# A change to a kernel

A Trainium2 kernel in raw Bass. Each change is traced through the code before it is run; then its result is given, and at the end why.

## The inputs

From the reference program:

~~~python
D_MODEL = 1024
BATCH = 1
SEQ = 512
DEPTH = 1
N_MIXERS = 4
QBLOCK = 128
NORM_EPS = 1e-6
NEG_BIG = -1e30
F32 = jnp.float32
DA_HEADS = 8
DA_HEAD_DIM = 64
DA_IN_WIDTH = 3 * DA_HEADS * 2 * DA_HEAD_DIM
NSA_HEADS = 16
NSA_KV_GROUPS = 2
NSA_HEAD_DIM = 64
NSA_QBLOCK = 64
CMP_BLOCK = 32
CMP_STRIDE = 16
CMP_HIDDEN = 256
SEL_BLOCK = 64
N_SELECT = 8
WINDOW = 512
NSA_IN_WIDTH = NSA_HEADS * NSA_HEAD_DIM + 6 * NSA_KV_GROUPS * NSA_HEAD_DIM + 3 * NSA_HEADS
GDN_HEADS = 8
GDN_HEAD_DIM = 128
GDN_CHUNK = 64
GDN_IN_WIDTH = 4 * GDN_HEADS * GDN_HEAD_DIM + 2 * GDN_HEADS
CONV_WIDTH = 4
LRU_WIDTH = D_MODEL
LRU_BLOCKS = 4
LRU_C = 8.0
N_GROUPS = 4
EXPERTS_PER_GROUP = 4
N_EXPERTS = N_GROUPS * EXPERTS_PER_GROUP
TOP_K_IN_GROUP = 2
D_EXPERT = 512
CTX_LEN = 256
GRID_W = 64
F_WIDTH = D_MODEL // 2
F_GROUPS = 4
F_GROUP_DIM = F_WIDTH // F_GROUPS
HEAD_DIM = 64
NA_WIDTH = D_MODEL - F_WIDTH
NA_HEADS = NA_WIDTH // HEAD_DIM
MIX_WIDTH = F_WIDTH + NA_WIDTH
WIN_ROWS_MAX = 8
def setup_inputs(seed=0):
    out = dict(first_inputs(seed))
    for name, value in second_inputs(seed + 1).items():
        if name != "x":
            out[name + "_2"] = value
    return out
def setup_inputs(seed=0):
    import zlib
    import numpy as np
    out = dict(_drawn_inputs(seed))
    spreads = {}
    factors = {'norm_ffn': 2.993,
     'da_q_norm': 4.668,
     'da_k_norm': 3.983,
     'da_lambda_q1': 2.874,
     'da_lambda_k2': 7.724,
     'da_subln': 3.412,
     'moe_b_group': 4.564,
     'moe_b_router': 8.0,
     'ctx_2': 2.855,
     'norm_g_2': 7.559,
     'b_ada_2': 3.702,
     'q_norm_g_2': 8.0,
     'k_norm_g_2': 8.0,
     'rel_bias_2': 40.174}
    for name, (base, spread) in spreads.items():
        noise = np.random.default_rng([zlib.crc32(name.encode()), seed]).standard_normal(out[name].shape)
        drawn = base * np.exp(spread * noise) if base else spread * noise
        out[name] = jnp.asarray(drawn.astype(out[name].dtype))
    for name, factor in factors.items():
        out[name] = (out[name] * factor).astype(out[name].dtype)
    return out
~~~

## The kernel

This version passes the check below. Parts that the changes do not touch are left out, as marked.

~~~python
from contextlib import ExitStack
import numpy as np
import concourse.bass as bass
from concourse import mybir
ALU = mybir.AluOpType
ACT = mybir.ActivationFunctionType
AX = mybir.AxisListType
F32 = mybir.dt.float32
I32 = mybir.dt.int32
U32 = mybir.dt.uint32
P = 128
SEQ, D = 512, 1024
TT = SEQ // P
# ... lines 14 to 17 left out
CH = 512
# ... lines 19 to 22 left out
EXPERTS = GROUPS * PER_GROUP
# ... lines 24 to 26 left out
PASSES = 3
QUADS = EXPERTS // 4
SETS = QUADS * PASSES
SPILL = 10
ROWS = (SETS + SPILL) * P
# ... lines 32 to 44 left out
SLOTS = 6
# ... lines 46 to 59 left out
def attention_steps(s):
    todo = []
    pair, second = divmod(s, 2)
    if s < V_STEPS:
        todo.append(("v", 3 * pair + second))
    if s < TT * HEADS:
        todo.append(("scores", s))
    if 1 <= s <= TT * HEADS:
        todo.append(("pd", s - 1))
    if 2 <= s < TT * HEADS + 2:
        todo.append(("pdT", s - 2))
    if 16 <= s < TT * HEADS + 16:
        todo.append(("w_out", s - 16))
    if 3 <= s < TT * HEADS + 3:
        todo.append(("pv", s - 3))
    if s < V_STEPS and second:
        todo.append(("v", 3 * pair + 2))
    for name, at in (("o_raw0", 6), ("o_raw1", 10), ("o_mean", 11), ("o_norm", 12), ("oT", 14),
                     ("x_add0", 19), ("x_add1", 23)):
        t, rest = divmod(s - at, HEADS)
        if 0 <= t < TT and rest == 0:
            todo.append((name, t))
    if s == HEADS * TT + 5:
        todo.append(("ctx", 0))
    if HEADS * TT + 7 <= s < HEADS * TT + 11:
        todo.append(("cxT", s - HEADS * TT - 7))
    if s == HEADS * TT + 8:
        todo.append(("norm2", 0))
    if HEADS * TT + 11 <= s < HEADS * TT + 15:
        todo.append(("xT2", s - HEADS * TT - 11))
    return todo
ATTENTION_STEPS = HEADS * TT + 16
def moe_steps():
    todo = [("x", 0)]
# ... lines 94 to 104 stand in the diff
        if q < QUADS - 1:
            todo.append(("x", c + 2))
    return todo
# ... lines 108 to 111 left out
    return W_MOE + 12 * q + 4 * m + r
PROJ2 = ([("ck", t) for t in range(CT)]
         + [(part, t) for part in ("k", "v", "q") for t in range(TT)] + [("u", t) for t in (0, 2, 1, 3)]
# ... lines 115 to 120 stand in the diff
OUT_AT = [10, 12, 14, 16]
EVEN, ODD = FREQ // 2 + 1, FREQ // 2
def mixer_steps(s):
    todo = []
    if s < PAIRS:
        todo.append(("scores", s))
    if s in FOURIER_AT:
        todo.append(("fourier", FOURIER_AT.index(s)))
    if s in OUT_AT:
        todo.append(("out_f", OUT_AT.index(s)))
    if 2 <= s < PAIRS + 2:
        todo.append(("pv", s - 2))
    for name, at in (("diag", 4), ("gate", 5)):
        c, late = divmod(s - at, 4)
        if 0 <= c < TT and late == 0:
            todo.append((name, c))
    if 1 <= s <= PAIRS:
        todo.append(("pT", s - 1))
    return todo
MIXER_STEPS = PAIRS + 2
def build(nc, ctx, A, out):
    def sb(name, shape, dt=F32):
        return ctx.enter_context(nc.sbuf_tensor(name, shape, dt))
    def sem(name):
        return ctx.enter_context(nc.semaphore(name))
    x = sb("x", [P, TT, D])
    buf_a = sb("buf_a", [P, 4096])
    buf_b = sb("buf_b", [P, 4096])
    buf_c = sb("buf_c", [P, 4096])
    buf_d = sb("buf_d", [P, 4096])
    ring = sb("ring", [P, SLOTS, 4096])
# ... lines 152 to 154 left out
    o_sb = sb("o_sb", [P, D])
    ident = sb("ident", [P, P])
# ... lines 157 to 184 left out
    r_b = sb("r_b", [P, TT, 4])
    r_c = sb("r_c", [P, TT, 4])
    r_m = sb("r_m", [P, 6, TT])
    picks = sb("picks", [P, 2, TT, EXPERTS])
    sel_pad = sb("sel_pad", [P, 2 * TT + 1, EXPERTS])
    row_96 = sb("row_96", [P, EXPERTS])
    set_from = sb("set_from", [P, SETS + 1])
    set_f = sb("set_f", [P, 2 * TT])
    slot_f = sb("slot_f", [P, 2 * TT])
    full_tiles = sb("full_tiles", [P, 4, EXPERTS])
    weight = sb("weight", [P, 2, TT])
    row_f = sb("row_f", [P, 2, TT])
    iota16 = sb("iota16", [P, 16])
    prio = sb("prio", [P, 4])
    row_i = sb("row_i", [P, 2, TT], I32)
    tok_i = sb("tok_i", [P, TT], I32)
    spill_i = sb("spill_i", [P, SPILL + 1], I32)
    place_f = sb("place_f", [P, 2, TT])
    tok_f = sb("tok_f", [P, TT])
    idx = sb("idx", [P, SETS + 1], I32)
# ... lines 205 to 214 left out
    ada_rows = s_buf[:, 0]
    cond_pad = o_sb[:, 0:KD * 32].rearrange("p (k n) -> p k n", n=32)
    fold = o_sb[:, KD * 32:KD * 32 + 32]
# ... lines 218 to 223 stand in the diff
    in_set = s_buf[:, 0, 1, 256:256 + 2 * TT * (SETS + 1)].rearrange("p (i s) -> p i s", i=2 * TT)
    set_pick = s_buf[:, 1, 1, 0:2 * TT * SETS].rearrange("p (i s) -> p i s", i=2 * TT)
    slot_pick = pd[:, :, :].rearrange("p a (b n) -> p (a b) n", n=P)
# ... lines 227 to 230 left out
    hT = buf_b[:, :].rearrange("p (k n) -> p k n", k=KD)
    oT = hT
    qT = buf_c[:, :].rearrange("p (h n) -> p h n", h=HEADS)
    kT = buf_d[:, :].rearrange("p (h n) -> p h n", h=HEADS)
    xs2 = buf_c[:, :].rearrange("p (t d) -> p t d", t=TT)
    xT2 = buf_a[:, :].rearrange("p (k n) -> p k n", k=KD)
    xgT = buf_a[:, :].rearrange("p (b k n) -> p b k n", b=4, k=KD)
    xg = buf_b[:, 0:2048].rearrange("p (b d) -> p b d", b=2)
    y_sb = buf_b[:, 2048:4096].rearrange("p (b d) -> p b d", b=2)
    sg = buf_c[:, 0:1536].rearrange("p (b f) -> p b f", b=3)
    hidT = buf_c[:, 1536:3072].rearrange("p (b f) -> p b f", b=3)
    hid = buf_c[:, 3072:4096].rearrange("p (b f) -> p b f", b=2)
    yg = buf_c[:, :].rearrange("p (b d) -> p b d", b=4)
    gate_diag = o_sb[:].rearrange("p (k n) -> p k n", k=KD)
    rden_diag = o_sb[:].rearrange("p (h g n) -> p h g n", h=2, g=4)
    q2T = buf_c[:, 0:2048].rearrange("p (g n) -> p g n", g=4)
    k2T = buf_c[:, 2048:4096].rearrange("p (g n) -> p g n", g=4)
    cx = buf_d[:, 0:2048].rearrange("p (t d) -> p t d", t=CT)
    cxT = buf_d[:, 2048:4096].rearrange("p (k n) -> p k n", k=KD)
    u = buf_d[:, 0:2048].rearrange("p (t n) -> p t n", t=TT)
    yT = u
    fgT = buf_d[:, 2048:4096].rearrange("p (f n) -> p f n", f=4)
# ... lines 253 to 256 left out
    ckT = ring[:, 1, 0:1024].rearrange("p (g n) -> p g n", g=4)
    cv = ring[:, 1, 1024:2048].rearrange("p (t n) -> p t n", t=CT)
    cv_kept = buf_d[:, 0:1024].rearrange("p (t n) -> p t n", t=CT)
    ngT = ring[:, 1, 2048:4096].rearrange("p (f n) -> p f n", f=4)
    rel = ring[:, 2, 0:8 * 8 * REL_W].rearrange("p (r h n) -> p r h n", r=8, h=8)
    bias = [ring[:, 3, 0:2048], ring[:, 3, 2048:4096], ring[:, 5, 2048:4096]]
    seqT = ring[:, 2, 0:2048].rearrange("p (g n) -> p g n", g=4)
    sin_part = ring[:, 2, 2048:2048 + 4 * 384].rearrange("p (g n) -> p g n", g=4)
    dft_in = ring[:, 4, 0:4 * FREQ].rearrange("p (a k n) -> p a k n", a=2, k=2)
    dft = ring[:, 4, 2048:3072].rearrange("p (k o n) -> p k o n", k=2, o=2)
    xn_d = nc.dram_tensor("xn_d", (SEQ, D), F32).ap()
    ids_d = nc.dram_tensor("ids_d", (ROWS, 1), I32).ap()
    y_d = nc.dram_tensor("y_d", (ROWS, D), F32).ap()
# ... lines 270 to 274 left out
    full = {c: [sem(f"{c}_full{i}") for i in range(2)] for c in ("sc", "tp", "mm")}
    free = {c: [sem(f"{c}_free{i}") for i in range(2)] for c in ("sc", "tp", "mm")}
    bufs = {"sc": SC, "tp": TP, "mm": MM}
    turn = {}
    count = {"sc": 0, "tp": 0, "mm": 0}
    def book(c, *key):
        turn[(c, *key)] = count[c]
        count[c] += 1
# ... lines 283 to 325 left out
    for name, m in moe_steps():
# ... lines 327 to 329 left out
        elif name in ("gate", "up"):
            book("mm", name, m)
        elif name == "hid":
# ... lines 333 to 338 stand in the diff
            book("tp", "x3T", 1)
        if x3_tile_in(*item) is not None:
# ... lines 341 to 345 left out
    for s in range(MIXER_STEPS):
        for name, m in mixer_steps(s):
# ... lines 348 to 358 left out
            elif name == "gate":
# ... lines 360 to 367 left out
    def buf(c, n):
        return bufs[c][n % 2]
    def claim(eng, c, n, more=0):
        if n >= 2:
            eng.wait_ge(free[c][n % 2], more + n // 2)
    def filled(eng, c, n, more=0):
        eng.wait_ge(full[c][n % 2], more + (n // 2 + 1))
    def drained(eng, c, n, more=0):
        eng.wait_ge(free[c][n % 2], more + (n // 2 + 1))
    def fill(ins, c, n):
        ins.then_inc(full[c][n % 2], 1)
    def drain(ins, c, n):
        ins.then_inc(free[c][n % 2], 1)
# ... lines 381 to 405 left out
    rows_ready = sem("rows_ready")
    y_zeroed = sem("y_zeroed")
    xn_stored, ids_zeroed, ids_stored = sem("xn_stored"), sem("ids_zeroed"), sem("ids_stored")
    iota_ready = sem("iota_ready")
    pick_ready = sem("pick_ready")
    xg_ready = [sem(f"xg_ready{b}") for b in range(2)]
# ... lines 412 to 417 stand in the diff
    spill_w, spill_idx, spill_x, spill_y = sem("spill_w"), sem("spill_idx"), sem("spill_x"), sem("spill_y")
    second_loaded = sem("second_loaded")
# ... lines 420 to 442 left out
    def spill_count(eng):
        eng.wait_ge(spill_ready, 1)
        return eng.value_load(spill_i[0:1, SPILL:SPILL + 1], min_val=0, max_val=SPILL)
    block = ctx.enter_context(nc.Block())
    @block.sync
    def _(sp):
        def load(i, src, k=KD):
            dst = ring[:, i % SLOTS, :].rearrange("p (k n) -> p k n", k=k)
# ... lines 451 to 509 left out
        for i in [0, 1, 2, 4, 5, 3, *range(SLOTS, len(order))]:
# ... lines 511 to 517 left out
            elif i == 2:
                sp.wait_ge(y_zeroed, 16)
# ... lines 520 to 537 left out
        def load2(name, src, k=KD, n=512):
            i, _ = slot_of[name]
            sp.dma_start(ring[:, i, 0:k * n].rearrange("p (k n) -> p k n", k=k), src).then_inc(w_landed[i], 16)
# ... lines 541 to 581 left out
    def _(pe):
        mm, transpose = nc.tensor.matmul, nc.tensor.transpose
# ... lines 584 to 782 left out
        def gate_or_up(m, s):
# ... lines 784 to 795 left out
            fill(last, "mm", n)
        def hid_transposes(s):
            drained(pe, "mm", turn["mm", "up", s])
            n = turn["tp", "hid", s]
            claim(pe, "tp", n)
            transposes(n, [hid[:, s % 2, g * P:(g + 1) * P] for g in range(FC)])
        def down(s):
            n = turn["sc", "down", s]
            claim(pe, "sc", n)
            drained(pe, "tp", turn["tp", "hid", s])
# ... lines 806 to 815 left out
            fill(last, "sc", n)
        for name, s in moe_steps():
            if name == "x":
                x_transposes(s)
            elif name == "gate":
                gate_or_up(0, s)
            elif name == "up":
                gate_or_up(1, s)
            elif name == "hid":
# ... lines 825 to 830 stand in the diff
                drained(pe, "tp", turn["tp", "hid", s])
                drained(pe, "sc", turn["sc", "down", s])
            pe.sem_inc(spill_pe, 1)
            with pe.Fori(0, SPILL) as o:
                with pe.If(spills > o):
                    pe.wait_ge(spill_act, 3 * o + 1)
                    pe.wait_ge(spill_x, 16 * o + 16)
                    for g in range(KD):
                        last = transpose(TP[g // 4][:, g % 4 * P:(g % 4 + 1) * P], xg[:, 0, g * P:(g + 1) * P], ident[:])
# ... lines 840 to 842 left out
                    for m, w in enumerate((ring[:, 1, :], ring[:, 2, :])):
# ... lines 844 to 848 left out
                    for g in range(FC):
                        last = transpose(TP[0][:, g * P:(g + 1) * P], hid[:, 0, g * P:(g + 1) * P], ident[:])
# ... lines 851 to 853 left out
                    for m in range(2):
                        for f in range(FC):
                            last = mm(SC[1][:, m, :], hidT[:, 0, f * P:(f + 1) * P],
                                      ring[:, 1, f * D + m * CH:f * D + (m + 1) * CH], start=(f == 0), stop=(f == FC - 1))
                    last.then_inc(spill_pe, 1)
            pe.wait_ge(spills_done, 1)
        def chunk2(name, k=KD, n=512):
            i, landings = slot_of[name]
            pe.wait_ge(w_landed[i], landings)
            return ring[:, i, 0:k * n].rearrange("p (k n) -> p k n", k=k)
        def x3_transposes(t):
            pe.wait_ge(xs3_ready, t + 1)
            for b in range(2):
# ... lines 867 to 872 stand in the diff
            if (what, t) == ("k", 0):
                x3_transposes(0)
            claim(pe, "mm", n)
            w = chunk2(source[what])
            for k in range(KD):
                tile = slice(t * P, (t + 1) * P)
                if what == "k" and k % 4 == 0:
                    drained(pe, "tp", turn["tp", "x3T", 2 * t + k // 4])
                if what == "ck":
                    left, right = cxT[:, k, tile], w[:, k, :]
                elif what in ("ng", "fg"):
                    left, right = w[:, k, tile], x3T[:, k, :]
                else:
                    left, right = x3T[:, k, tile], w[:, k, :]
# ... lines 887 to 892 stand in the diff
                drained(pe, "mm", turn["mm", *QK2[j]])
                n = turn["tp", "qkT2", j]
                claim(pe, "tp", n)
                transposes(n, [pd[:, j % 2, g * P:(g + 1) * P] for g in range(4)])
        def out_products(n, t, first):
            claim(pe, "sc", n)
# ... lines 899 to 903 left out
            fill(last, "sc", n)
        drained(pe, "tp", turn["tp", "qkT2", len(QK2) - 2])
        drained(pe, "tp", turn["tp", "qkT2", len(QK2) - 1])
        for s in range(MIXER_STEPS):
            for name, m in mixer_steps(s):
                c, g = divmod(m, 4)
                if name == "scores":
                    n = turn["sc", "scores2", m]
                    claim(pe, "sc", n)
# ... lines 913 to 918 left out
                    fill(last, "sc", n)
                elif name == "fourier":
                    n = turn["sc", "fourier", m]
                    claim(pe, "sc", n)
# ... lines 923 to 992 left out
    def _(act):
        S = nc.scalar
# ... lines 995 to 1003 left out
        def v_copy(i):
# ... lines 1005 to 1007 left out
            drain(S.copy(v[:, t, (c - QK_CHUNKS) * CH:(c - QK_CHUNKS + 1) * CH], buf("mm", n)), "mm", n)
        for i in range(UNITS_FIRST):
# ... lines 1010 to 1032 left out
            if i in ADA_ROWS_AFTER:
# ... lines 1034 to 1038 left out
                drain(S.copy(ada_rows[:, c % 2, :], buf("tp", n)), "tp", n)
# ... lines 1040 to 1045 left out
        for s in range(ATTENTION_STEPS):
            for name, m in attention_steps(s):
# ... lines 1048 to 1057 left out
                elif name == "pdT":
                    n = turn["tp", "pdT", m]
                    filled(act, "tp", n)
                    drain(S.copy(pT[:, m % 2, 0:(t + 1) * P], buf("tp", n)[:, 0:(t + 1) * P]), "tp", n)
# ... lines 1062 to 1091 left out
                elif name == "xT2":
                    n = turn["tp", "xT2", 2 * m]
                    filled(act, "tp", n)
                    drain(S.copy(xT2[:, 2 * m, 0:LAST], buf("tp", n)[:, 0:LAST]), "tp", n)
# ... lines 1096 to 1098 left out
        drain(S.copy(xT2[:, 0:4, LAST:SEQ], buf("tp", n).rearrange("p (k n) -> p k n", k=4)), "tp", n)
        n = turn["mm", "router_T"]
        filled(act, "mm", n)
        drain(S.copy(logit_T, buf("mm", n)[0:20, :]), "mm", n)
# ... lines 1103 to 1106 left out
        for c in range(2):
            n = turn["mm", "g_x", c]
            filled(act, "mm", n)
            drain(S.copy(g_x[:, c * 512:(c + 1) * 512], buf("mm", n)), "mm", n)
        n = turn["sc", "cv"]
        filled(act, "sc", n)
        drain(S.copy(cv_kept, buf("sc", n)), "sc", n)
        def y_copy(s):
            n = turn["sc", "down", s]
            filled(act, "sc", n)
            if s >= 2:
# ... lines 1118 to 1123 stand in the diff
                n = turn["mm", "gate", s]
                filled(act, "mm", n)
                if s >= PASSES:
                    drained(act, "mm", turn["mm", "up", s - PASSES])
                ins = S.activation(sg[:, s % 3, :], buf("mm", n), ACT.Silu)
                drain(ins, "mm", n)
            elif name == "hid":
                n = turn["tp", "hid", s]
                filled(act, "tp", n)
# ... lines 1133 to 1138 stand in the diff
            act.sem_inc(spill_y, 16)
            act.sem_inc(spill_act, 1)
            with act.Fori(0, SPILL) as o:
                with act.If(spills > o):
# ... lines 1143 to 1145 left out
                    S.copy(hidT[:, 0, :], TP[0]).then_inc(spill_act, 1)
                    act.wait_ge(spill_pe, 4 * o + 5)
                    act.wait_ge(spill_y, 16 * o + 16)
                    S.copy(y_sb[:, 0, :].rearrange("p (m n) -> p m n", m=2), SC[1]).then_inc(spill_act, 1)
                    act.wait_ge(spill_act, 3 * o + 4)
                    act.dma_start(y_d[bass.ds(o * P + SETS * P, P), :], y_sb[:, 0, :]).then_inc(spill_y, 16)
        act.sem_inc(spills_done, 1)
        drained(act, "sc", turn["sc", "cv"])
        S.copy(cv, cv_kept).then_inc(cv_moved, 1)
# ... lines 1155 to 1161 left out
        def norm3_squares(t):
            act.wait_ge(x2_ready, t + 1)
            if t >= 2:
                act.wait_ge(ssq_ready, 8 + t - 1)
            S.activation(s_buf[:, t % 2].rearrange("p a n -> p (a n)"), x[:, t, :], ACT.Square,
                         accum_out=ssq[:, t:t + 1]).then_inc(ssq_ready, 1)
        def x3_scaled(t):
            n = turn["tp", "x3T", 2 * t]
            filled(act, "tp", n)
            for k in range(4):
                last = S.activation(x3T[:, k, t * P:(t + 1) * P], buf("tp", n)[:, k * P:(k + 1) * P], ACT.Identity,
                                    bias=mod_sh[:, 0, k:k + 1], scale=mod_g[:, 0, k:k + 1])
# ... lines 1174 to 1185 stand in the diff
            if (what, t) in QK2:
                qk_squares(QK2.index((what, t)))
            else:
                filled(act, "mm", n)
                if what == "v":
                    if t >= 2:
                        act.wait_ge(v_stored[t % 2], 16)
                    drain(S.copy(o_sb[:, (t % 2) * 512:(t % 2 + 1) * 512], buf("mm", n)), "mm", n)
                    drained(act, "mm", n)
                    act.dma_start(v_d[t * P:(t + 1) * P, :], o_sb[:, (t % 2) * 512:(t % 2 + 1) * 512]).then_inc(v_stored[t % 2], 16)
                elif what == "u":
                    if t < 2:
                        drain(S.copy(u[:, t, :], buf("mm", n)), "mm", n)
                else:
                    dst = ngT if what == "ng" else fgT
                    drain(S.activation(dst[:, t, :], buf("mm", n), ACT.Silu), "mm", n)
            if i >= 1 and PROJ2[i - 1] in QK2:
                j = QK2.index(PROJ2[i - 1])
                what, t = QK2[j]
                n = turn["tp", "qkT2", j]
                filled(act, "tp", n)
                if what == "q":
# ... lines 1208 to 1212 left out
                else:
                    dst = ckT if what == "ck" else k2T
                    drain(S.activation(dst[:, :, t * P:(t + 1) * P], buf("tp", n).rearrange("p (g n) -> p g n", g=4),
                                       ACT.Copy, scale=qk_gain2[:, 1:2]), "tp", n)
        for s in range(MIXER_STEPS):
            for name, m in mixer_steps(s):
# ... lines 1219 to 1228 left out
                elif name == "fourier" and m < 4:
# ... lines 1230 to 1233 left out
                    if m < 2:
                        drain(S.copy(seqT[:, 2 * m:2 * m + 2, :], buf("sc", n)), "sc", n)
                    else:
                        S.copy(sin_part[:, 2 * (m - 2):2 * (m - 2) + 2, :], buf("sc", n)[:, :, 128:512]).then_inc(sin_ready, 1)
                elif name == "pT":
                    for hh in range(2):
                        n = turn["tp", "pT2", 2 * m + hh]
                        filled(act, "tp", n)
                        drain(S.copy(pT[:, hh, :], buf("tp", n)), "tp", n)
    @block.vector
    def _(dve):
        V = nc.vector
        links = [0]
        def link(ins):
            links[0] += 1
            ins.then_inc(dve_done, 1)
            dve.wait_ge(dve_done, links[0])
        def norm1(t):
            dve.wait_ge(ssq_ready, t + 1)
            V.tensor_scalar(ms[:, t:t + 1], ssq[:, t:t + 1], 1.0 / D, EPS, ALU.mult, ALU.add).then_inc(ms_ready, 1)
# ... lines 1254 to 1264 left out
        V.tensor_reduce(fold, ident[:].rearrange("p (j b) -> p b j", b=32), AX.X, ALU.add).then_inc(fold_ready, 1)
# ... lines 1266 to 1308 left out
        V.scalar_tensor_tensor(out=mod_g[:], in0=mod_g[:], scalar=1.0, in1=norm_g[:].unsqueeze(1).to_broadcast([P, 2, KD]),
                               op0=ALU.add, op1=ALU.mult).then_inc(mod_ready, 1)
# ... lines 1311 to 1315 left out
        V.tensor_tensor(w_rt[:], w_rt[:], gain2[:].unsqueeze(2).to_broadcast([P, KD, 20]), ALU.mult).then_inc(w_rt_ready, 1)
# ... lines 1317 to 1322 left out
        def norm2(tiles):
            for t in tiles:
                dve.wait_ge(ssq_ready, 4 + t + 1)
                V.tensor_scalar(ms[:, 4 + t:5 + t], ssq[:, 4 + t:5 + t], 1.0 / D, EPS, ALU.mult, ALU.add).then_inc(ms_ready, 1)
# ... lines 1327 to 1331 left out
        for s in range(ATTENTION_STEPS):
            for name, m in attention_steps(s):
# ... lines 1334 to 1342 left out
                        last = V.tensor_tensor_reduce(out=s_buf[:, b, c, 0:w], in0=buf("sc", n)[:, c, 0:w],
                                                      in1=dist[:, 512 - w:512], scale=-2.0 ** -(h + 1), scalar=3.0e38,
                                                      op0=ALU.add, op1=ALU.min, accum_out=nmx[:, b, c:c + 1])
# ... lines 1346 to 1356 left out
                elif name in ("o_raw0", "o_raw1"):
# ... lines 1358 to 1362 left out
                    drain(V.tensor_tensor(o_sb[:, g * 512:(g + 1) * 512].rearrange("p (h e) -> p h e", h=4),
# ... lines 1364 to 1375 left out
                elif name in ("x_add0", "x_add1"):
# ... lines 1377 to 1379 left out
                    xt = x[:, m, c * CH:(c + 1) * CH]
                    drain(V.tensor_tensor(xt, xt, buf("mm", n), ALU.add), "mm", n)
                elif name == "ctx":
                    for t in range(CT):
                        dve.wait_ge(c_ssq_ready, t + 1)
                        V.tensor_scalar(cssq[:, 1, t:t + 1], cssq[:, 0, t:t + 1], 1.0 / D, EPS, ALU.mult, ALU.add).then_inc(c_ms_ready, 1)
# ... lines 1386 to 1388 left out
                elif name == "norm2":
# ... lines 1390 to 1392 left out
                    V.tensor_tensor(gate_diag, ident[:].unsqueeze(1).to_broadcast([P, KD, P]),
                                    gate_col[:].unsqueeze(2).to_broadcast([P, KD, P]), ALU.mult).then_inc(gate_ready, 1)
# ... lines 1395 to 1406 left out
        drain(V.tensor_tensor(logit[:], buf("mm", n)[:, 0:TT * 20].rearrange("p (t e) -> p t e", t=TT),
                              b_rt[:].unsqueeze(1).to_broadcast([P, TT, 20]), ALU.add), "mm", n)
# ... lines 1409 to 1428 left out
        link(V.scalar_tensor_tensor(out=in_group[:], in0=e_pick[:, 0], scalar=-4.0, in1=in_group[:],
                                    op0=ALU.mult, op1=ALU.add))
# ... lines 1431 to 1437 left out
        V.tensor_tensor(sel[:], picks[:, 0], picks[:, 1], ALU.add).then_inc(sel_ready, 1)
# ... lines 1439 to 1446 left out
        drain(V.tensor_copy(place, buf("mm", n)[:, 0:(TT + 1) * 16].rearrange("p (t e) -> p t e", e=16)), "mm", n)
# ... lines 1448 to 1454 left out
        link(V.tensor_tensor(in_set, at_row.unsqueeze(2).to_broadcast([P, 2 * TT, SETS + 1]),
                             set_from[:].unsqueeze(1).to_broadcast([P, 2 * TT, SETS + 1]), ALU.is_ge))
        V.tensor_tensor(set_pick, in_set[:, :, 0:SETS], in_set[:, :, 1:SETS + 1], ALU.subtract)
        link(V.tensor_reduce(set_f[:], in_set[:, :, 1:SETS + 1], AX.X, ALU.add))
        link(V.scalar_tensor_tensor(out=slot_f[:], in0=set_f[:], scalar=-float(P), in1=at_row,
                                    op0=ALU.mult, op1=ALU.add))
        dve.wait_ge(iota_ready, 1)
        for i in range(2 * TT):
            c, t = divmod(i, TT)
            V.tensor_scalar(slot_pick[:, i, :], slots_iota, slot_f[:, i:i + 1], tok_f[:, t:t + 1],
                            ALU.is_equal, ALU.mult).then_inc(pick_ready, 1)
        n = turn["mm", "ids"]
        filled(dve, "mm", n)
        drain(V.tensor_copy(idx[:, 0:SETS], buf("mm", n)[:, 0:SETS]), "mm", n)
# ... lines 1469 to 1475 left out
        before = s_buf[:, 0, 0, 0:SPILL * EXPERTS].rearrange("p (o e) -> p o e", o=SPILL)
        spill_f = s_buf[:, 0, 1, 0:SPILL + 1]
        link(V.tensor_tensor(before, upto.unsqueeze(1).to_broadcast([P, SPILL, EXPERTS]),
                             iota16[:, 0:SPILL].unsqueeze(2).to_broadcast([P, SPILL, EXPERTS]), ALU.is_le))
        V.tensor_reduce(spill_f[:, 0:SPILL], before, AX.X, ALU.add)
        link(V.tensor_copy(spill_f[:, SPILL:SPILL + 1], upto[:, EXPERTS - 1:EXPERTS]))
# ... lines 1482 to 1485 left out
        link(V.tensor_scalar(spill_base, spill_base, float(P), float(SETS * P - CAP), ALU.mult, ALU.add))
        link(V.tensor_tensor(step_back, row_96[:], spill_base, ALU.subtract))
        link(V.tensor_scalar(r_a[:], place[:, 0:TT, :], float(CAP), None, ALU.is_lt))
        link(V.tensor_tensor(r_a[:], r_a[:], step_back.unsqueeze(1).to_broadcast([P, TT, EXPERTS]), ALU.mult))
        link(V.tensor_tensor(r_a[:], r_a[:], spill_base.unsqueeze(1).to_broadcast([P, TT, EXPERTS]), ALU.add))
        link(V.tensor_tensor(r_a[:], r_a[:], place[:, 0:TT, :], ALU.add))
# ... lines 1492 to 1498 stand in the diff
                filled(dve, "tp", n)
                drain(V.tensor_tensor(xgT[:, s % 4, 4 * half_row:4 * half_row + 4, :],
                                      buf("tp", n).rearrange("p (k n) -> p k n", k=4),
                                      gain2[:, 4 * half_row:4 * half_row + 4].unsqueeze(2).to_broadcast([P, 4, P]),
                                      ALU.mult), "tp", n)
        def by_row(ap):
            return ap.rearrange("p (q k) -> p q k", k=FC)
# ... lines 1506 to 1511 stand in the diff
                filled(dve, "mm", n)
                if s >= 2:
                    filled(dve, "tp", turn["tp", "hid", s - 2])
                drain(V.tensor_tensor(hid[:, s % 2, :].rearrange("p (k q) -> p q k", k=FC), by_row(sg[:, s % 3, :]),
                                      by_row(buf("mm", n)), ALU.mult), "mm", n)
        spills = spill_count(dve)
        with dve.If(spills > 0):
            with dve.Fori(0, SPILL) as o:
                with dve.If(spills > o):
                    dve.wait_ge(spill_pe, 4 * o + 2)
                    for half_row in range(2):
                        last = V.tensor_tensor(xgT[:, 0, 4 * half_row:4 * half_row + 4, :],
                                               TP[half_row].rearrange("p (k n) -> p k n", k=4),
                                               gain2[:, 4 * half_row:4 * half_row + 4].unsqueeze(2).to_broadcast([P, 4, P]),
                                               ALU.mult)
                    last.then_inc(spill_dve, 1)
# ... lines 1528 to 1541 stand in the diff
            V.tensor_scalar(ms[:, t:t + 1], ssq[:, t:t + 1], 1.0 / D, EPS, ALU.mult, ALU.add).then_inc(ms_ready, 1)
        def norm3(t):
            dve.wait_ge(rstd_ready, 8 + t + 1)
            V.tensor_scalar(xs3[:, t, :], x[:, t, :], rstd[:, t:t + 1], None, ALU.mult).then_inc(xs3_ready, 1)
        def x3_scaled(t):
            n = turn["tp", "x3T", 2 * t + 1]
            filled(dve, "tp", n)
            for k in range(4, KD):
                last = V.tensor_scalar(x3T[:, k, t * P:(t + 1) * P], buf("tp", n)[:, (k - 4) * P:(k - 3) * P],
                                       mod_g[:, 0, k:k + 1], mod_sh[:, 0, k:k + 1], ALU.mult, ALU.add)
            drain(last, "tp", n)
        def qk_norm(j):
            b = j % 2
            dve.wait_ge(sq_ready, qk_from + j + 1)
            link(V.tensor_reduce(qk_st[:, b, 0, :], pT[:, b, :].rearrange("p (g d) -> p g d", d=DH), AX.X, ALU.add))
            V.tensor_scalar(qk_st[:, b, 1, :], qk_st[:, b, 0, :], 1.0 / DH, EPS, ALU.mult, ALU.add).then_inc(qk_ms_ready, 1)
            dve.wait_ge(qk_rstd_ready, qk_from + j + 1)
            n = turn["mm", *QK2[j]]
            filled(dve, "mm", n)
            if j >= 2:
                filled(dve, "tp", turn["tp", "qkT2", j - 2])
# ... lines 1563 to 1581 stand in the diff
            tile = x3_tile_in(*QK2[j])
            if tile is not None:
                x3_scaled(tile)
            qk_norm(j)
# ... lines 1586 to 1589 left out
            V.tensor_tensor(u[:, 2 + k, :], u[:, k, :], buf("mm", n), ALU.subtract)
            drain(V.tensor_tensor(u[:, k, :], u[:, k, :], buf("mm", n), ALU.add), "mm", n)
# ... lines 1592 to 1602 left out
            drain(V.tensor_tensor(y[:, :, 257:512:2], odd[:, :, ::-1], sin_odd[:, :, ::-1], ALU.subtract), "sc", n)
        def gate_and_add(n, t, gated, signal):
            filled(dve, "sc", n)
            drain(V.tensor_tensor(gated.rearrange("p (a n) -> p a n", a=2), buf("sc", n),
                                  g_x[:].rearrange("p (a n) -> p a n", a=2), ALU.mult), "sc", n)
            drained(dve, "sc", n)
            V.tensor_tensor(x[:, t, :], x[:, t, :], gated, ALU.add).then_inc(signal, 1)
        for s in range(MIXER_STEPS):
            for name, m in mixer_steps(s):
# ... lines 1612 to 1616 left out
                    link(V.tensor_reduce(den[:, m % 2, :], buf("sc", n)[:, :, 256:512], AX.X, ALU.min))
# ... lines 1618 to 1629 left out
                    drain(V.tensor_tensor(mixT[:, 2 * (m - 4):2 * (m - 4) + 2, :], buf("sc", n),
                                          fgT[:, 2 * (m - 4):2 * (m - 4) + 2, :], ALU.mult), "sc", n)
# ... lines 1632 to 1643 left out
                elif name == "gate":
# ... lines 1645 to 1653 left out
                    ins = V.tensor_tensor(grid(mixT[:, 4:8, :]), back(buf("mm", n_o)), scaled, ALU.mult)
                    ins.then_inc(mix_ready, 1)
# ... lines 1656 to 1662 left out
    def _(pool):
        G = nc.gpsimd
        links = [0]
        def link(ins):
            links[0] += 1
            ins.then_inc(pool_done, 1)
            pool.wait_ge(pool_done, links[0])
        link(G.memset(half[:], -0.5))
        link(G.memset(ones[:], 1.0))
        G.affine_select(out=ident[:], in_=ones[:], compare_op=ALU.is_equal, fill=0.0, base=0,
# ... lines 1673 to 1681 left out
        G.memset(o_sb[:, 0:KD * 32], 0.0)
        link(G.iota(dist, pattern=[[1, 512]], base=P - 512, channel_multiplier=-1,
                    allow_small_or_imprecise_dtypes=True))
        G.affine_select(out=dist, in_=dist, compare_op=ALU.is_ge, fill=-BIG, base=512 - P,
                        pattern=[[-1, 512]], channel_multiplier=1).then_inc(pool_consts, 1)
        G.affine_select(out=tri[:], in_=ones[:], compare_op=ALU.is_gt, fill=0.0, base=0,
# ... lines 1688 to 1691 left out
        G.iota(set_from[:], pattern=[[P, SETS + 1]], base=0, channel_multiplier=0, allow_small_or_imprecise_dtypes=True)
# ... lines 1693 to 1697 left out
        pool.dma_start(ids_d.rearrange("(p c) a -> p (c a)", p=P), zeros[:, 0:ROWS // P].bitcast(I32)).then_inc(ids_zeroed, 16)
        for i in range(QK_CHUNKS * TT):
            pool.wait_ge(qk_ms_ready, i + 1)
            power(qk_st[:, i % 2, 2, :], qk_st[:, i % 2, 1, :], 8, qk_rstd_ready)
        filled(pool, "tp", turn["tp", "ada_rows", 4])
        link(G.memset(ring[:, 0, 0:D], 0.0))
        pool.dma_start(y_d[SETS * P:ROWS, :].rearrange("(p s) n -> p s n", p=P),
                       ring[:, 0, 0:D].unsqueeze(1).to_broadcast([P, SPILL, D])).then_inc(y_zeroed, 16)
        for t in range(TT):
            pool.wait_ge(o_ms_ready, t + 1)
            power(o_st[:, 2, :], o_st[:, 1, :], 8, o_rstd_ready)
        for t in range(CT):
            pool.wait_ge(c_ms_ready, t + 1)
            power(cssq[:, 2, t:t + 1], cssq[:, 1, t:t + 1], 1, c_rstd_ready)
        for tiles in (range(TT - 1), [TT - 1]):
# ... lines 1713 to 1715 left out
            if len(tiles) > 1:
                G.iota(slots_iota, pattern=[[1, P]], base=0, channel_multiplier=0,
# ... lines 1718 to 1723 left out
        for s in range(SETS):
            if s >= 2:
                filled(pool, "tp", turn["tp", "x", s - 2, 1])
            pool.indirect_dma_start(out=xg[:, s % 2, :], out_offset=None, in_=xn_d,
                                    in_offset=bass.IndirectOffsetOnAxis(ap=idx[:, s:s + 1], axis=0)
                                    ).then_inc(xg_ready[s % 2], 16)
        pool.wait_ge(rows_ready, 1)
        pool.wait_ge(ids_zeroed, 16)
        spills = spill_count(pool)
        with pool.If(spills > 0):
            for c in range(2):
                for t in range(TT):
                    pool.indirect_dma_start(out=ids_d, out_offset=bass.IndirectOffsetOnAxis(ap=row_i[:, c, t:t + 1], axis=0),
                                            in_=tok_i[:, t:t + 1], in_offset=None).then_inc(ids_stored, 16)
            pool.wait_ge(ids_stored, 8 * 16)
        for o in range(SPILL):
            with pool.If(spills > o):
                pool.wait_ge(spill_pe, 4 * o + 1)
                pool.dma_start(idx[:, SETS:SETS + 1], ids_d[(SETS + o) * P:(SETS + o + 1) * P, :]).then_inc(spill_idx, 16)
                pool.wait_ge(spill_idx, 16 * (o + 1))
                pool.indirect_dma_start(out=xg[:, 0, :], out_offset=None, in_=xn_d,
                                        in_offset=bass.IndirectOffsetOnAxis(ap=idx[:, SETS:SETS + 1], axis=0)
                                        ).then_inc(spill_x, 16)
# ... lines 1747 to 1756 stand in the diff
                                        in_offset=bass.IndirectOffsetOnAxis(ap=row_i[:, c, t:t + 1], axis=0)
                                        ).then_inc(yg_ready[i % 4], 16)
        def norm3_power(t):
            pool.wait_ge(ms_ready, 8 + t + 1)
            power(rstd[:, t:t + 1], ms[:, t:t + 1], 1, rstd_ready)
# ... lines 1762 to 1776 stand in the diff
                            mask[:, i, :].unsqueeze(1).unsqueeze(1).to_broadcast([P, ROWS_G, H2, KC]),
                            rel[:, :, :, shift:shift + KC], ALU.subtract).then_inc(bias_ready, 1)
        for j in range(CT, len(QK2)):
# ... lines 1780 to 1834 left out
~~~

## The check

Each version is built for the chip and then run in the instruction-level simulator with its race detector on. The run must end, and the outputs must be finite and agree with the reference within bounds. A version can fail by a data race, a semaphore race, a deadlock, NaN or inf, wrong values, a read of memory that it has not written, or a refusal by the build. The simulator fills memory that was never written with NaN and refuses most reads of bytes that still belong to an earlier tile.

## Change 1, to the kernel above

~~~diff
--- before.py
+++ after.py
@@ -94,11 +94,14 @@
     for q in range(QUADS):
         a, b, c = (PASSES * q + p for p in range(PASSES))
         if q == 0:
-            todo += [("gate", a), ("x", b), ("gate", b), ("x", c), ("gate", c)]
+            todo += [("gate", a), ("x", b), ("gate", b), ("x", c), ("gate", c), ("picks", 0)]
         else:
             todo += [("gate", a), ("x", c), ("gate", b), ("gate", c)]
         todo += [("up", a), ("up", b), ("hid", a), ("up", c)]
-        todo += [("hid", b), ("down", a), ("hid", c), ("down", b)]
+        todo += [("hid", b), ("down", a)]
+        if q == 0:
+            todo.append(("last_T", 0))
+        todo += [("hid", c), ("down", b)]
         if q < QUADS - 1:
             todo.append(("x", c + 1))
         todo.append(("down", c))
@@ -115,6 +118,8 @@
          + [(part, t) for part in ("ng", "fg") for t in range(TT)])
 QK2 = [item for item in PROJ2 if item[0] in ("ck", "k", "q")]
 PAIRS = TT * H2 // 2
+def last_rows_in(what, t, k):
+    return 2 * t + k // 4 if what == "ck" and k % 4 == 3 else None
 def x3_tile_in(what, t):
     return t + 1 if what == "k" and t < TT - 1 else None
 FOURIER_AT = [0, 1, 3, 4, 6, 8]
@@ -218,6 +223,9 @@
     zeros = s_buf[:, 1, 1, P:2 * P]
     sel = sel_pad[:, TT:2 * TT, :]
     logit_T = pT[0:20, 0, :]
+    last_pick = o_sb[:, 0:512]
+    kept = r_c[:, 0:2, :].rearrange("p c t -> p (c t)")
+    w_last = r_b[:, 0:2, :].rearrange("p c t -> p (c t)")
     slots_iota = s_buf[:, 1, 0, 0:P]
     place = s_buf[:, 0, 0, 384:384 + (TT + 1) * EXPERTS].rearrange("p (t e) -> p t e", e=EXPERTS)
     r_d = s_buf[:, 0, 0, 256:384].rearrange("p (c t e) -> p c t e", c=2, t=TT)
@@ -333,6 +341,10 @@
             book("tp", "hid", m)
         elif name == "down":
             book("sc", "down", m)
+        elif name == "last_T":
+            book("mm", "last_T")
+    for t in range(TT):
+        book("sc", "last", t)
     for i, item in enumerate(PROJ2):
         if item == ("k", 0):
             book("tp", "x3T", 0)
@@ -412,6 +424,9 @@
     y_stored = [sem(f"y_stored{b}") for b in range(2)]
     yg_ready = [sem(f"yg_ready{i}") for i in range(8)]
     x2_ready = sem("x2_ready")
+    yg_used = sem("yg_used")
+    last_ready = sem("last_ready")
+    y_last_ready = sem("y_last_ready")
     out_stored = sem("out_stored")
     spill_ready = sem("spill_ready")
     spill_pe, spill_dve, spill_act = sem("spill_pe"), sem("spill_dve"), sem("spill_act")
@@ -825,6 +840,15 @@
                 hid_transposes(s)
             elif name == "down":
                 down(s)
+            elif name == "last_T":
+                n = turn["mm", "last_T"]
+                claim(pe, "mm", n)
+                for i in range(2 * TT):
+                    c, t = i % 2, i // 2
+                    pe.wait_ge(last_ready, i + 1)
+                    last = mm(buf("mm", n)[:, t * P:(t + 1) * P], slot_pick[:, c * TT + t, :], ident[:],
+                              start=(c == 0), stop=(c == 1))
+                fill(last, "mm", n)
         spills = spill_count(pe)
         with pe.If(spills > 0):
             for s in (SETS - 2, SETS - 1):
@@ -867,6 +891,16 @@
                 n = turn["tp", "x3T", 2 * t + b]
                 claim(pe, "tp", n)
                 transposes(n, [xs3[:, t, k * P:(k + 1) * P] for k in range(4 * b, 4 * b + 4)])
+        def last_rows(t):
+            n = turn["sc", "last", t]
+            claim(pe, "sc", n)
+            if t == 0:
+                drained(pe, "mm", turn["mm", "last_T"])
+                pe.wait_ge(y_last_ready, 1)
+            for c in range(2):
+                last = mm(buf("sc", n)[:, c, :], last_pick[:, t * P:(t + 1) * P],
+                          y_sb[:, (SETS - 1) % 2, c * 512:(c + 1) * 512], start=True, stop=True)
+            fill(last, "sc", n)
         source = {"ck": "k", "k": "k", "v": "v", "q": "q", "u": "f_in", "ng": "na_gate", "fg": "f_gate"}
         for i, (what, t) in enumerate(PROJ2):
             n = turn["mm", what, t]
@@ -887,6 +921,8 @@
                 last = mm(buf("mm", n), left, right, start=(k == 0), stop=(k == KD - 1))
                 if k == 5 and x3_tile_in(what, t) is not None:
                     x3_transposes(x3_tile_in(what, t))
+                if last_rows_in(what, t, k) is not None:
+                    last_rows(last_rows_in(what, t, k))
             fill(last, "mm", n)
             if i >= 1 and PROJ2[i - 1] in QK2:
                 j = QK2.index(PROJ2[i - 1])
@@ -1118,6 +1154,9 @@
                 act.wait_ge(y_stored[s % 2], 16 * (s // 2))
             drain(S.copy(y_sb[:, s % 2, :].rearrange("p (m n) -> p m n", m=2), buf("sc", n)), "sc", n)
             drained(act, "sc", n)
+            if s == SETS - 1:
+                act.sem_inc(y_last_ready, 1)
+                return
             act.dma_start(y_d[s * P:(s + 1) * P, :], y_sb[:, s % 2, :]).then_inc(y_stored[s % 2], 16)
         for name, s in moe_steps():
             if name == "gate":
@@ -1133,6 +1172,10 @@
                 drain(S.copy(hidT[:, s % 3, :], buf("tp", n)), "tp", n)
             elif name == "down":
                 y_copy(s)
+            elif name == "last_T":
+                n = turn["mm", "last_T"]
+                filled(act, "mm", n)
+                drain(S.copy(last_pick, buf("mm", n)), "mm", n)
         spills = spill_count(act)
         with act.If(spills > 0):
             act.wait_ge(y_stored[0], 16 * SETS // 2)
@@ -1174,12 +1217,12 @@
             drain(last, "tp", n)
         for i, (what, t) in enumerate(PROJ2):
             n = turn["mm", what, t]
-            if (what, t) == ("ck", 1):
-                norm3_squares(0)
+            if what == "ck":
+                if t == 1:
+                    norm3_squares(1)
+                norm3_squares(2 * t)
             if (what, t) == ("k", 0):
-                norm3_squares(1)
                 x3_scaled(0)
-                norm3_squares(2)
                 norm3_squares(3)
             if x3_tile_in(what, t) is not None:
                 x3_scaled(x3_tile_in(what, t))
@@ -1492,7 +1535,20 @@
         for c in range(2):
             link(V.tensor_tensor(picks[:, c], picks[:, c], r_a[:], ALU.mult))
             link(V.tensor_reduce(row_f[:, c, :], picks[:, c], AX.X, ALU.add))
-        V.tensor_copy(row_i[:], row_f[:]).then_inc(rows_ready, 1)
+        pick_rows = row_f[:].rearrange("p c t -> p (c t)")
+        def last_picks():
+            in_last = set_pick[:, :, SETS - 1]
+            w_rows = weight[:].rearrange("p c t -> p (c t)")
+            V.tensor_scalar(kept, in_last, -1.0, 1.0, ALU.mult, ALU.add)
+            link(V.tensor_tensor(w_last, w_rows, in_last, ALU.mult))
+            link(V.tensor_tensor(pick_rows, pick_rows, kept, ALU.mult))
+            V.tensor_tensor(w_rows, w_rows, kept, ALU.mult)
+            V.tensor_copy(row_i[:], row_f[:]).then_inc(rows_ready, 1)
+            for i in range(2 * TT):
+                c, t = i % 2, i // 2
+                j = c * TT + t
+                V.tensor_scalar(slot_pick[:, j, :], slots_iota, slot_f[:, j:j + 1], w_last[:, j:j + 1],
+                                ALU.is_equal, ALU.mult).then_inc(last_ready, 1)
         def x_copy(s):
             for half_row in range(2):
                 n = turn["tp", "x", s, half_row]
@@ -1506,6 +1562,8 @@
         for name, s in moe_steps():
             if name == "x":
                 x_copy(s)
+            elif name == "picks":
+                last_picks()
             elif name == "up":
                 n = turn["mm", "up", s]
                 drained(dve, "mm", turn["mm", "gate", s])
@@ -1528,14 +1586,19 @@
                     dve.wait_ge(spill_act, 3 * o + 2)
                     V.tensor_tensor(hid[:, 0, :].rearrange("p (k q) -> p q k", k=FC), by_row(sg[:, 0, :]),
                                     by_row(SC[0][:, 1, :]), ALU.mult).then_inc(spill_dve, 1)
-        def add_rows(t):
+        def add_gathered(t):
             for c in range(2):
                 dve.wait_ge(yg_ready[(2 * t + c) % 4], 16 * ((2 * t + c) // 4 + 1))
-                ins = V.scalar_tensor_tensor(out=x[:, t, :], in0=yg[:, (2 * t + c) % 4, :], scalar=weight[:, c, t:t + 1],
-                                             in1=x[:, t, :], op0=ALU.mult, op1=ALU.add)
-                if c == 0:
-                    link(ins)
-            ins.then_inc(x2_ready, 1)
+                link(V.scalar_tensor_tensor(out=x[:, t, :], in0=yg[:, (2 * t + c) % 4, :], scalar=weight[:, c, t:t + 1],
+                                            in1=x[:, t, :], op0=ALU.mult, op1=ALU.add))
+            dve.sem_inc(yg_used, 1)
+        def add_last(t):
+            n = turn["sc", "last", t]
+            filled(dve, "sc", n)
+            xt = x[:, t, :].rearrange("p (c n) -> p c n", c=2)
+            drain(V.tensor_tensor(xt, xt, buf("sc", n), ALU.add), "sc", n)
+            drained(dve, "sc", n)
+            dve.sem_inc(x2_ready, 1)
         qk_from = QK_CHUNKS * TT
         def norm3_mean(t):
             dve.wait_ge(ssq_ready, 8 + t + 1)
@@ -1563,19 +1626,23 @@
             drain(V.tensor_tensor(pd[:, b, :].rearrange("p (g d) -> p g d", d=DH),
                                   buf("mm", n).rearrange("p (g d) -> p g d", d=DH),
                                   qk_st[:, b, 2, :].unsqueeze(2).to_broadcast([P, 8, DH]), ALU.mult), "mm", n)
-        qk_norm(0)
-        add_rows(0)
+        add_gathered(0)
+        add_last(0)
+        add_gathered(1)
         norm3_mean(0)
         norm3(0)
-        qk_norm(1)
-        add_rows(1)
-        x3_scaled(0)
-        add_rows(2)
+        qk_norm(0)
+        add_last(1)
+        add_gathered(2)
         norm3_mean(1)
         norm3(1)
+        add_last(2)
+        add_gathered(3)
         norm3_mean(2)
         norm3(2)
-        add_rows(3)
+        qk_norm(1)
+        add_last(3)
+        x3_scaled(0)
         norm3_mean(3)
         norm3(3)
         for j in range(CT, len(QK2)):
@@ -1747,10 +1814,10 @@
                 pool.wait_ge(spill_y, 16 * (o + 2))
         pool.wait_ge(y_zeroed, 16)
         pool.wait_ge(y_stored[0], 16 * SETS // 2)
-        pool.wait_ge(y_stored[1], 16 * SETS // 2)
+        pool.wait_ge(y_stored[1], 16 * (SETS // 2 - 1))
         def gather_rows(t):
             if t >= 2:
-                pool.wait_ge(x2_ready, t - 1)
+                pool.wait_ge(yg_used, t - 1)
             for c in range(2):
                 i = 2 * t + c
                 pool.indirect_dma_start(out=yg[:, i % 4, :], out_offset=None, in_=y_d,
@@ -1762,15 +1829,15 @@
         def qk_power(j):
             pool.wait_ge(qk_ms_ready, QK_CHUNKS * TT + j + 1)
             power(qk_st[:, j % 2, 2, :], qk_st[:, j % 2, 1, :], 8, qk_rstd_ready)
-        gather_rows(0)
-        gather_rows(1)
+        for t in range(3):
+            gather_rows(t)
+        norm3_power(0)
         qk_power(0)
-        norm3_power(0)
-        gather_rows(2)
+        gather_rows(3)
+        norm3_power(1)
+        norm3_power(2)
         qk_power(1)
-        gather_rows(3)
-        for t in range(1, TT):
-            norm3_power(t)
+        norm3_power(3)
         def bias_table(i):
             shift = (16, 8, 0)[i]
             G.tensor_tensor(bias[i].rearrange("p (h r n) -> p r h n", h=H2, r=ROWS_G),
~~~

### Trace

1. The hunks, in order.
 - `moe_steps`: adds `("picks", 0)` after gate 2 and `("last_T", 0)` after down 0.
 - `last_rows_in`: new placement function.
 - Views: `last_pick` = `o_sb[:, 0:512]`; `kept` and `w_last` are 8 columns each of `r_c` and `r_b`.
 - Booking: one "mm" turn for last_T, four "sc" turns for last.
 - Semaphores: `yg_used`, `last_ready`, `y_last_ready`.
 - PE: eight products for last_T; `last_rows` inside the ck products.
 - ACT: set 11 is no longer stored to `y_d`; last_T is copied; the norm3 squares move.
 - DVE: `last_picks` alters `row_f`, `row_i`, `weight` and `slot_pick`; `add_rows` splits in two.
 - Pool: `y_stored[1]` target drops from 96 to 80; gathers wait on `yg_used`; the order changes.

2. Pick arithmetic. `set_pick[:, :, 11]` is `in_set[11] - in_set[12]`, so it is 1 for rows 1408 to 1535. For those picks `kept = 0`, the row becomes 0 and the gathered weight becomes 0, while `w_last` keeps the weight. Other picks keep their row and weight. The (c t) order agrees in `set_f`, `weight` and `row_f`, and all operands are [P, 8]. `link` after the `w_last` product also covers `kept`, because VectorE is strict FIFO. `row_i` is copied after the linked row product. `w_rows` is rewritten unlinked, but the later `rows_ready` increment, Pool's wait and `yg_ready` precede its read.

3. Does `slot_pick` still belong to the ids product? DVE passed `filled(dve, "mm", n)` for ids before `last_picks`, so that PE read is over. `qk_norm(0)` rewrites `pd` only after ck 0 fills, which follows last_T on PE. `set_pick` occupies `s_buf[:,1,1,0:96]` and `slots_iota` occupies `s_buf[:,1,0,0:128]`. The printed `before` and `spill_f` are in half 0, and `norm3_squares(1)` waits for `x2_ready` 2. Some intervening DVE lines are left out.

4. last_T. With `i = 0, 1`, c = 0, 1 at t = 0; the middle trip i = 4 has t = 2, c = 0; i = 7 ends at t = 3, c = 1. DVE increments in the same order, so `last_ready >= i + 1` covers the right tile. The result is [slot, token], summed over c. Each two-product group ends before the next `start=True`. The Trainium skill's PSUM page says `first_mm` clears bits over the bank, not data, so finished columns survive.

5. Does the extra mm turn lock? Its relative turns are gates 0, 1, 2, ups 3, 4, 5, last_T 6. Turn 6 waits for up 1, already drained by DVE. Gate 3 takes turn 7 after up 2; gate 4 takes turn 8 after ACT drains last_T. ACT reaches last_T after down 0, as does PE. DVE produces the picks before up 0. No cycle.

6. `o_sb`: the ACT write follows the fill of last_T, hence every earlier PE product. PE reads it after `drained(pe, "mm", turn["mm", "last_T"])`. The next printed overwrite is v, after ck on PE. `y_sb[:, 1]` is copied, drained, then announced by `y_last_ready`; the spill path writes only `y_sb[:, 0]`. Set 11 waits for `y_stored[1] >= 80`, supplied by sets 1, 3, 5, 7, 9. Pool waits for 96 on semaphore 0 and 80 on semaphore 1. Those counts agree.

7. `last_rows_in` gives 0 at (ck 0, k 3), 1 at k 7, then 2 and 3 in ck 1. Each product writes 512 fp32 columns of its own SC half. Last 2 claims after `add_last(0)`, last 3 after `add_last(1)`. `add_last(1)` follows `qk_norm(0)`, which needs ck 0; ck 0 fills after last 0, and last 1 needs only the ACT drain of down 11. This closes.

8. Later order. ACT runs squares 0, qk 0, squares 1, squares 2, qk 1, the qkT2 copy, `x3_scaled(0)`, squares 3. DVE supplies `x2_ready` 1 and 2 before ACT needs tile 1, and 3 after norm3(1). Pool's order of powers 0, qk 0, 1, 2, qk 1, 3 matches DVE. `add_last(3)` precedes DVE's `x3_scaled(0)`, and squares 3 follows ACT's, so mean 3 can proceed. No circular wait appears.

9. `yg` has four buffers. Gather 2 reuses 0 and 1 after `yg_used` 1; gather 3 reuses 2 and 3 after `yg_used` 2. Both linked additions precede each increment. `add_last` waits for its own PSUM drain before `x2_ready`. The `xs3` line is left out, but tile 3 is normalized only after all last-row reads.

10. The spill scatter. If `spills > 0`, eight scatters write `ids_d` at `row_i`. Every last-set pick now carries row 0, so several unordered writes hit `ids_d[0]`. The Trainium skill's DMA page says repeated scatter indices within one DMA must be avoided, since one write lands. The value is not consumed: only rows from `(SETS + o) * P` are read. It remains an unordered write pair whenever spilling occurs, and the printed inputs do not settle whether it does.

11. Who writes all of `y_d`? The stores cover sets 0 to 10, rows 0 to 1407. The Pool fill `pool.dma_start(y_d[SETS * P:ROWS, :]...` covers rows 1536 to 2815. The removed store alone covered rows 1408 to 1535; on the printed lines nobody writes those 128 rows now. The spill stores also begin at row 1536.

12. Does any gather name them? `in_=y_d` is the whole tensor. By index, last-set picks go to row 0, so no indexed row is unwritten. Yet the zero fill has no indexed reader either: a spill row is gathered only after its spill block stored all 128 rows, and no pick points there when spills is 0. The fill and its `y_zeroed` wait make sense only if the full declared source must be initialized. Under that reading, the first gather meets rows 1408 to 1535 as never-written memory. Under an indexed-only check it passes. This is an inference from the fill, not a proof.

13. Weighing. Arithmetic, PSUM turns, semaphore counts and `yg` reuse close. The hole in `y_d` under `in_=y_d` exists on every schedule and input, and the otherwise needless zero fill points to it mattering. The duplicate row 0 in `ids_d` ranks below it as evidence because it needs a spill. The forecast is a refused read of unwritten `y_d` rows at the first result gather, held with moderate confidence.

Verdict before the run: it reads memory that it has not written, or goes out of bounds (chance of passing: 44 in 100).

### Result

The version failed with a data race.

~~~text
RaceCondition: Single-core race (core 0)
WRITE(buf_c) without proper synchronization with prior op READ(buf_c) which is PE instruction #2068, but this WRITE is only synchronized with PE instructions through #2051. The current op is SDMA packets on SWDGE queue 0 (qPoolDynamic) engines 0,1,2,3,4,5,6,7,8,9,10,11,12,13,14,15 (#20 on engine 0).
Prior Instruction I-2970 :  PE Matmult out=[dt.float32@psum_set+512:[[4096, 32], [1, 512]]] in=[dt.float32@ring_set+8704:[[24576, 128], [1, 512]], dt.float32@buf_c_set+2560:[[4096, 128], [1, 32]]] start_tensor_calc=True stop_tensor_calc=False tile_size=(128, 32) tile_position=(0, 0) 
Current Instruction I-6494 :  PL DMACopy out=[dt.float32@buf_c_set+2048:[[4096, 128], [1, 1024]]] in=[dt.float32@y_d_set:[[1024, 2816], [1, 1024]], dt.int32@row_i_set+1:[[8, 128], [1, 1]], R[Pool_last_index_6492]] queue=qPoolDynamic mode=Copy oob_is_err=True cce_op=AluOpType.bypass single_packet=False ant_dge_precooked=False  update:S[yg_ready2]+=16
~~~

## Trying a fix

The message pairs a Pool write of `buf_c` columns 2048 to 3071 with a PE read from 2560. The write is `yg[:, 2, :]`, gathered with `row_i` entry 1 (c = 0, t = 1); the read is `hidT[:, 2, ...]`, likely in `down(11)`. Formerly `y_stored[1] >= 96` needed set 11's store, which followed the fill of down 11. The change removes that store and lowers the count to 80, so sets 10 and 9 release Pool while down 11 may still read. Pool needs an order after down 11. `y_last_ready` supplies it: ACT raises it after `filled` and the drain, without a store. The removed store was also the only printed writer of `y_d` rows 1408 to 1535, inside the gathers' `in_=y_d`; extending the fill restores their coverage.

~~~diff
--- before.py
+++ after.py
@@ -1769,6 +1769,6 @@
         filled(pool, "tp", turn["tp", "ada_rows", 4])
         link(G.memset(ring[:, 0, 0:D], 0.0))
-        pool.dma_start(y_d[SETS * P:ROWS, :].rearrange("(p s) n -> p s n", p=P),
-                       ring[:, 0, 0:D].unsqueeze(1).to_broadcast([P, SPILL, D])).then_inc(y_zeroed, 16)
+        pool.dma_start(y_d[(SETS - 1) * P:ROWS, :].rearrange("(p s) n -> p s n", p=P),
+                       ring[:, 0, 0:D].unsqueeze(1).to_broadcast([P, SPILL + 1, D])).then_inc(y_zeroed, 16)
         for t in range(TT):
             pool.wait_ge(o_ms_ready, t + 1)
@@ -1816,4 +1816,5 @@
         pool.wait_ge(y_stored[0], 16 * SETS // 2)
         pool.wait_ge(y_stored[1], 16 * (SETS // 2 - 1))
+        pool.wait_ge(y_last_ready, 1)
         def gather_rows(t):
             if t >= 2:
~~~

Every gather now follows ACT's drain of down 11, hence all its `hidT` reads. ACT's copy needs no result gather, so the wait closes no cycle, and one increment meets the count of 1. The fill now covers 11 blocks, 1408 rows, with the same source row and increment; no remaining store reaches rows 1408 to 1535. The remaining risk is a later fault in the reordered second half or in left-out lines, which keeps the confidence moderate. Chance of passing: 77 in 100.

The patched version passed the check.

The pass confirms the patch as a whole; neither hunk ran alone, so the need for the longer fill is not proven, and the patched version was not run on a chip. The wait cures the race and keeps the change. It also holds `gather_rows(0)` behind `down(11)`, though slots 0 and 1 do not overlap the `hidT` slot of set 11; a wait in front of `gather_rows(1)`, which writes slots 2 and 3, could do (not run). The body of `down` is left out, so that the read belongs to `down(11)` is inferred from the address and the `hidT` slot. The repeated scatter to `ids_d` row 0 remains when spills occur, within one DMA as well as between them; the spill blocks do not read that row.

## Why change 1 failed

The deciding rule is the message's: a write must be synchronized with the prior read. Before the change, set 11's store carried that order from PE through ACT to Pool, and `gather_rows(1)` has no wait of its own that could replace it. The Trainium skill's overview calls unsynced concurrent access to the same memory a real hazard, so a chip could multiply overwritten hidden values (not run).

The trace in hindsight. Step 6 wrongly closed the lowered `y_stored[1]` wait with "Those counts agree". It checked that 80 is reachable, not what 96 had protected. Step 9 then treated `yg` only as reused between gathers and never asked who used `buf_c` before the first one. The printed views answer it: 11 % 3 = 2 puts set 11's `hidT` at 2560:3072, inside `yg[:, 2]`, and `down(11)` is the last item of `moe_steps`. Step 13 carried both errors on when it said that semaphore counts and `yg` reuse close.

Steps 11 and 12 counted the unfilled rows 1408 to 1535 correctly, but the forecast rested on a refusal that this result does not show.

Step 10's repeated scatter row 0 remains in the patched version when spills occur. Repeats can also fall inside one DMA, which step 10 did not spell out; that row is not read by the spill blocks.

To carry over. When a change removes a DMA store or lowers the wait on its semaphore, list every read and write which that wait also ordered, including the inputs of the products behind the store, against each view of the buffer written next.
